# A change to a kernel

A Trainium2 kernel in raw Bass. Each change is traced through the code before it is run; then its result is given, and at the end why.

## The inputs

From the reference program:

~~~python
D_MODEL = 1024
BATCH = 1
SEQ = 256
DEPTH = 2
CHUNK = 64
N_EVEN = (DEPTH + 1) // 2
N_ODD = DEPTH // 2
EPS = 1e-6
ATT_HEADS = 8
ATT_HEAD_DIM = 64
ATT_WIDTH = ATT_HEADS * ATT_HEAD_DIM
ATT_LEFT_CHUNKS = 8
ATT_BAND = (ATT_LEFT_CHUNKS + 1) * CHUNK
ATT_MAX_REL = 128
POOL_WINDOWS = (2, 4, 8, 16)
POOL_GROUPS = 4
POOL_GROUP_DIM = 128
POOL_WIDTH = POOL_GROUPS * POOL_GROUP_DIM
SGU_BLOCK = 128
SGU_GROUPS = 4
SGU_GROUP_DIM = 128
SGU_WIDTH = SGU_GROUPS * SGU_GROUP_DIM
SB_HEADS = 8
SB_HEAD_DIM = 64
SB_WIDTH = SB_HEADS * SB_HEAD_DIM
SB_QBLOCK = 128
EVEN_IN = 3 * ATT_WIDTH + POOL_WIDTH
EVEN_MIX = ATT_WIDTH + POOL_WIDTH
ODD_IN = 2 * SGU_WIDTH + 3 * SB_WIDTH
ODD_MIX = SGU_WIDTH + SB_WIDTH
N_GROUPS = 4
N_EXP_PER_GROUP = 8
TOP_K = 2
EXPERT_FF = 256
kernel_name = "hybrid_chunk_stream_hmoe"
_drawn_inputs = setup_inputs
def setup_inputs(seed: int = 0) -> dict:
    key = jax.random.key(seed)
    ks = jax.random.split(key, 24)
    f32 = jnp.float32
    def nrm(k, shape, scale):
        return jax.random.normal(k, shape, f32) * scale
    def gain(k, shape):
        return 1.0 + 0.1 * jax.random.normal(k, shape, f32)
    G, E, F = N_GROUPS, N_EXP_PER_GROUP, EXPERT_FF
    return {
        "x": jax.random.normal(ks[0], (BATCH, SEQ, D_MODEL), f32),
        "mix_norm_even": gain(ks[1], (N_EVEN, D_MODEL)),
        "w_in_even": nrm(ks[2], (N_EVEN, D_MODEL, EVEN_IN), D_MODEL ** -0.5),
        "att_q_norm": gain(ks[3], (N_EVEN, ATT_HEAD_DIM)),
        "att_k_norm": gain(ks[4], (N_EVEN, ATT_HEAD_DIM)),
        "att_rel_bias": nrm(ks[5], (N_EVEN, ATT_HEADS, 2 * ATT_MAX_REL + 1), 0.5),
        "pool_w": nrm(ks[6], (N_EVEN, POOL_GROUPS, POOL_GROUP_DIM, POOL_GROUP_DIM), POOL_GROUP_DIM ** -0.5),
        "pool_scale": gain(ks[7], (N_EVEN, POOL_WIDTH)),
        "w_out_even": nrm(ks[8], (N_EVEN, EVEN_MIX, D_MODEL), EVEN_MIX ** -0.5),
        "mix_norm_odd": gain(ks[9], (N_ODD, D_MODEL)),
        "w_in_odd": nrm(ks[10], (N_ODD, D_MODEL, ODD_IN), D_MODEL ** -0.5),
        "sgu_v_norm": gain(ks[11], (N_ODD, SGU_WIDTH)),
        "sgu_w": nrm(ks[12], (N_ODD, SGU_GROUPS, SGU_BLOCK, SGU_BLOCK), SGU_BLOCK ** -0.5),
        "sgu_b": gain(ks[13], (N_ODD, SGU_GROUPS, SGU_BLOCK)),
        "w_out_odd": nrm(ks[14], (N_ODD, ODD_MIX, D_MODEL), ODD_MIX ** -0.5),
        "ffn_norm": gain(ks[15], (DEPTH, D_MODEL)),
        "w_router_group": nrm(ks[16], (DEPTH, D_MODEL, G), D_MODEL ** -0.5),
        "w_router_expert": nrm(ks[17], (DEPTH, D_MODEL, G * E), D_MODEL ** -0.5),
        "w_exp_gate": nrm(ks[18], (DEPTH, G, E, D_MODEL, F), D_MODEL ** -0.5),
        "w_exp_up": nrm(ks[19], (DEPTH, G, E, D_MODEL, F), D_MODEL ** -0.5),
        "w_exp_down": nrm(ks[20], (DEPTH, G, E, F, D_MODEL), F ** -0.5),
    }
def setup_inputs(seed=0):
    import zlib
    import numpy as np
    out = dict(_drawn_inputs(seed))
    spreads = {}
    factors = {}
    for name, (base, spread) in spreads.items():
        noise = np.random.default_rng([zlib.crc32(name.encode()), seed]).standard_normal(out[name].shape)
        drawn = base * np.exp(spread * noise) if base else spread * noise
        out[name] = __import__('jax').numpy.asarray(drawn.astype(out[name].dtype))
    for name, factor in factors.items():
        out[name] = (out[name] * factor).astype(out[name].dtype)
    return out
~~~

## The kernel

This version passes the check below. Parts that the changes do not touch are left out, as marked.

~~~python
from collections import namedtuple
from contextlib import ExitStack
import concourse.bass as bass
from concourse import mybir
import numpy as np
F32 = mybir.dt.float32
F32R = mybir.dt.float32r
I32 = mybir.dt.int32
U32 = mybir.dt.uint32
ALU = mybir.AluOpType
ACT = mybir.ActivationFunctionType
AX = mybir.AxisListType
P = 128
S = 256
T = S // P
D = 1024
KD = D // P
HEADS, DH = 8, 64
PAIRS = HEADS // 2
# ... lines 20 to 22 left out
GROUPS, EXPERTS, FF = 4, 8, 256
# ... lines 24 to 32 left out
EACH = 4
SLOTS = P // EACH
ALL = GROUPS * EXPERTS
QUADS = ALL // EACH
GU_CHUNKS, DOWN_CHUNKS = KD, 4
PER_QUAD = GU_CHUNKS + DOWN_CHUNKS
MOE_CHUNKS = QUADS * PER_QUAD
PROJ0, OUT0 = 0, 2 * len(EVEN_BLOCKS)
MOE0 = OUT0 + 4
PROJ1 = MOE0 + MOE_CHUNKS
# ... lines 43 to 58 left out
RING = [c for c in range(CHUNKS) if late_no(c) < 0]
SPILL_AT = 3
BEHIND = [RING[ring_no(c0 + SPILL_AT * PER_QUAD) + RAW] for c0 in MOE_C0]
C_ID, C_NTRI, C_NONE, C_LT, C_IOTA, C_EPS, C_REV = 0, 128, 256, 384, 512, 544, 545
C_GAIN = 549
C_N = 581
def hybrid_kernel(nc, x_in, stream, consts, even_pool, even_bias, even_cols, odd_sgu, odd_vgain,
                  routers, out):
    ctx = ExitStack()
    with ctx:
        def sem(name):
# ... lines 70 to 82 left out
        cst = fixed("cst", [P, C_N])
# ... lines 84 to 88 left out
        def at(name, shape, kib, dt=F32):
            return nc.alloc_sbuf_tensor_at(name, shape, dt, offset=arena + int(kib * 1024))
        late = [at(f"late{n}", [P, CH], kib) for n, kib in enumerate((36, 44, 28, 52, 60))]
        whi = at("whi", [P, SPLIT, CH], 52, F32R)
        ident = cst[:, C_ID:C_ID + P]
        negtri = cst[:, C_NTRI:C_NTRI + P]
        negones = cst[:, C_NONE:C_NONE + P]
        before = cst[:, C_LT:C_LT + P]
        iota1 = cst[:, C_IOTA:C_IOTA + SLOTS]
        eps = cst[:, C_EPS:C_EPS + 1]
        falling = cst[:, C_REV:C_REV + GROUPS]
        psum = ctx.enter_context(nc.psum_tensor("psum", [P, 8, W4], F32))
        def bank(b, n=W4):
            return psum[:, b, 0:n]
        raw_landed = [sem(f"raw_landed{i}") for i in range(RAW)]
        late_landed = [sem(f"late_landed{i}") for i in range(len(LATE[0]))]
        hi_done, lo_done, w_used = sem("hi_done"), sem("lo_done"), sem("w_used")
        x_landed, cst_landed, out_written = sem("x_landed"), sem("cst_landed"), sem("out_written")
# ... lines 107 to 110 left out
        def chunk_landed(eng, c):
            n = late_no(c)
            if n >= 0:
                eng.wait_ge(late_landed[n], 16 * (1 if c < PROJ1 else 2))
            else:
                eng.wait_ge(raw_landed[ring_no(c) % RAW], 16 * (ring_no(c) // RAW + 1))
        def load_chunk(sp, c):
            n = ring_no(c)
            if late_no(c) >= 0:
                late_free(sp, int(c >= PROJ1), late_no(c))
                sp.dma_start(chunk(c), stream[c]).then_inc(late_landed[late_no(c)], 16)
                return
            if n >= RAW:
                before_it = RING[n - RAW]
                if is_moe(before_it):
                    sp.wait_ge(moe_used, EACH * (moe_no(before_it) + 1))
                else:
                    sp.wait_ge(w_used, 2 * mixer_no(before_it) + 2)
            sp.dma_start(chunk(c), stream[c]).then_inc(raw_landed[n % RAW], 16)
        def late_free(sp, layer, n):
            if n >= 2:
                sp.wait_ge(w_used, 2 * (mixer_no((OUT0, OUT1)[layer]) + n))
# ... lines 133 to 139 stand in the diff
        def split_hi(act, c, parts=(0, 1)):
            for part in parts:
                n, cols = halves_of(c, part)
                chunk_landed(act, c)
                if n >= SPLIT:
                    act.wait_ge(w_used, 2 * (n - SPLIT) + part + 1)
                nc.scalar.copy(whi[:, n % SPLIT, cols], chunk(c)[:, cols]).then_inc(hi_done, 1)
        def split_lo(dve, c, parts=(0, 1)):
            for part in parts:
                n, cols = halves_of(c, part)
                dve.wait_ge(hi_done, 2 * n + part + 1)
                nc.vector.tensor_tensor(raw_lo[ring_no(c) % RAW][:, cols], chunk(c)[:, cols],
                                        whi[:, n % SPLIT, cols].bitcast(F32), ALU.subtract).then_inc(lo_done, 1)
        def split_ready(pe, c, part):
            pe.wait_ge(lo_done, 2 * mixer_no(c) + part + 1)
# ... lines 155 to 172 left out
        def cols_of(nb):
            return slice(nb * W4, (nb + 1) * W4)
        def square_act(act, ph, nb, h_sem, h_before):
            for t in range(T):
                n = 2 * nb + t
                act.wait_ge(h_sem, h_before + n + 1 if ph else h_before + 16)
                if ph or n:
                    act.wait_ge(norm.ssq_ready, 4 * ph + n)
                nc.scalar.activation(squared[:], h[:, t, cols_of(nb)], ACT.Square, accum_out=ssq[:, n:n + 1]
                                     ).then_inc(norm.ssq_ready, 1)
# ... lines 183 to 187 left out
        def rstd_dve(dve, ph):
            dve.wait_ge(norm.ssq_ready, 4 * (ph + 1))
# ... lines 190 to 197 stand in the diff
                    for t in range(T):
                        k = 2 * b + j
                        mm = nc.tensor.transpose(psum[:, 4 + b, j * S + t * P:j * S + (t + 1) * P],
                                                 h[:, t, k * P:(k + 1) * P], ident)
                mm.then_inc(norm.turned, 1)
# ... lines 203 to 205 left out
        def turned_hi(act, ph, hi, banks=range(4)):
            for b in banks:
                act.wait_ge(norm.turned, 4 * ph + b + 1)
                for j in range(2):
                    ins = nc.scalar.activation(hi[:, 2 * b + j, :], psum[:, 4 + b, j * S:(j + 1) * S], ACT.Copy,
                                               scale=gain_col(ph, 2 * b + j))
                ins.then_inc(norm.hi_ready, 1)
        def turned_lo(dve, ph, hi, lo, banks=range(4)):
            for b in banks:
                dve.wait_ge(norm.hi_ready, 4 * (ph // 2) + b + 1)
                for j in range(2):
                    k = 2 * b + j
                    ins = nc.vector.scalar_tensor_tensor(lo[:, k, :], psum[:, 4 + b, j * S:(j + 1) * S], gain_col(ph, k),
                                                         hi[:, k, :].bitcast(F32), ALU.mult, ALU.subtract)
                ins.then_inc(norm.lo_ready, 1)
        proj_out = [sem("proj_out0"), sem("proj_out1")]
        def project(pe, ph, layer, hi, lo, c0, nb, halves=(0, 1)):
            for kh in halves:
# ... lines 224 to 226 left out
                if nb >= 2 and kh == 0:
                    pe.wait_ge(proj_out[layer], 2 * (nb - 1))
# ... lines 229 to 237 left out
        def block_out(act, layer, c0, nb, dst, func=ACT.Copy):
            act.wait_ge(w_used, 2 * (mixer_no(c0) + 2 * nb + 2))
# ... lines 240 to 254 left out
        def residual(dve, layer, c0, nb):
            dve.wait_ge(w_used, 2 * (mixer_no(c0) + nb + 3))
# ... lines 257 to 275 left out
        ev = sems("even", "pool_c_landed", "cols_landed", "banded", "pooled_ready", "pool_done", "mixP_hi_ready",
                  "mixP_lo_ready", "bias_landed", "bias_masked", "ss_ready", "rms_ready", "qk_ready",
                  "qk_turned", "qT_ready", "scored", "biased", "nmax_ready", "probs_ready", "probs_turned",
                  "pt_act", "pt_dve", "pv_done", "att_ready", "att_turned", "mixA_hi_ready", "mixA_lo_ready")
# ... lines 280 to 302 left out
        def pool_weight_pe(pe):
            for g in range(4):
                if g % 2 == 0:
                    pe.wait_ge(ev.pooled_ready, g // 2 + 1)
                mm = nc.tensor.matmul(psum[:, 2 + g // 2, (g % 2) * S:(g % 2 + 1) * S],
                                      pool_c[:, g, 384:512], pooled[:, g, :], start=True, stop=True,
                                      skip_group_check=True)
# ... lines 310 to 330 left out
        def turn_pairs(pe, src, b0, signal):
            for t in range(T):
                for j in range(PAIRS):
                    mm = nc.tensor.transpose(psum[:, b0 + t, j * P:(j + 1) * P], src[:, t, j * P:(j + 1) * P], ident)
                mm.then_inc(signal, 1)
# ... lines 336 to 347 stand in the diff
                    if i % per == per - 1:
                        mm.then_inc(ev.scored, 1)
# ... lines 350 to 357 stand in the diff
            dve.wait_ge(ev.biased, 2 if t == 0 else 6)
            nc.vector.tensor_reduce(nmax[:, 8 * t:8 * t + 8], pb[t][:], AX.X, ALU.max, negate=True
# ... lines 360 to 375 left out
        def pt_copy(eng, signal, t, m):
# ... lines 377 to 379 left out
            copy(dst, bank(SCORES[t][m]).rearrange("p (j s) -> p j s", j=4)).then_inc(signal, 1)
# ... lines 381 to 388 left out
        def att_dve(dve, t):
            link(nc.vector.reciprocal(rinv[:, 8 * t:8 * t + 8], rsum[:, 8 * t:8 * t + 8]))
            dve.wait_ge(ev.pv_done, t + 1)
            for par in range(2):
                r = rinv[:, 8 * t + 4 * par:8 * t + 4 * par + 4]
                nc.vector.tensor_tensor(att[:, t, :].rearrange("p (i a d) -> p a i d", a=2, d=DH)[:, par],
                                        bank(4 + t).rearrange("p (i a d) -> p a i d", a=2, d=DH)[:, par],
                                        r.unsqueeze(2).to_broadcast([P, 4, DH]), ALU.mult).then_inc(ev.att_ready, 1)
# ... lines 397 to 540 left out
        hnT_hi1, hnT_lo1 = at("hnT_hi1", [P, KD, S], 0, F32R), at("hnT_lo1", [P, KD, S], 8, F32R)
# ... lines 542 to 552 left out
        od = sems("odd", "sgu_landed", "vgain_landed", "ssv_ready", "rmsv_ready", "vn_ready", "gated", "yc_ready",
                  "yc_turned", "mixC_hi_ready", "mixC_lo_ready", "qk_turned", "qT_ready", "z_done", "abs_ready",
                  "exp_ready", "ln_ready", "rest_ready", "sum_done", "stick_ready", "av_done", "mixD_hi_ready",
                  "mixD_lo_ready", "big_ready", "tril_ready")
        def odd_pool_loads(pool):
            pool.wait_ge(moe_used, EACH * (PER_QUAD * SPILL_AT + 1))
# ... lines 559 to 578 left out
        def z_pe(pe, par):
            rows = slice(64 * par, 64 * par + 64)
            z0, z1 = half_parts(z_banks)
            for i in range(PAIRS):
                nc.tensor.matmul(z0[:, i, :], kT1[rows, i, 0:P], qT1[rows, i, :], start=(i % 2 == 0), stop=False,
                                 skip_group_check=True)
            for i in range(PAIRS):
                mm = nc.tensor.matmul(z1[:, i, :], kT1[rows, i, P:S], qT1[rows, i, P:S], start=(i == 0), stop=False,
                                      skip_group_check=True)
            mm.then_inc(od.z_done, 1)
        def sum_pe(pe, par):
            z0, z1 = half_parts(z_banks)
            r0, r1 = half_parts(stick[par][:])
            pe.wait_ge(od.rest_ready, 3 * (par + 1))
# ... lines 593 to 599 left out
            for i in range(PAIRS):
                nc.tensor.matmul(z0[:, i, 0:P], bigid[:], tri[:], start=False, stop=True, skip_group_check=True)
                mm = nc.tensor.matmul(z1[:, i, :], bigid[:], tri[:], start=False, stop=True, skip_group_check=True)
            mm.then_inc(od.sum_done, 1)
# ... lines 604 to 621 stand in the diff
            turn_pairs(pe, q1_in, 4, od.qk_turned)
            odd_block(2, (0,))
# ... lines 624 to 647 left out
        def stick_act(act, par):
            soft = stick[par]
            act.wait_ge(od.z_done, par + 1)
            nc.scalar.activation(soft[:], z_banks, ACT.Abs).then_inc(od.abs_ready, 1)
            act.wait_ge(od.abs_ready, par + 1)
            nc.scalar.activation(soft[:], soft[:], ACT.Exp, scale=-1.0).then_inc(od.exp_ready, 1)
            act.wait_ge(od.exp_ready, par + 1)
            nc.scalar.activation(soft[:], soft[:], ACT.Ln, bias=1.0).then_inc(od.ln_ready, 1)
        def stick_dve(dve, par):
            rest = stick[par]
            r0, r1 = half_parts(rest[:])
            dve.wait_ge(od.ln_ready, par + 1)
            nc.vector.scalar_tensor_tensor(rest[:], z_banks, 0.0, rest[:], ALU.max, ALU.add).then_inc(od.rest_ready, 1)
            dve.wait_ge(od.rest_ready, 3 * par + 1)
            mask = before.unsqueeze(1).to_broadcast([P, 4, P])
            nc.vector.tensor_tensor(r0[:, :, 0:P], r0[:, :, 0:P], mask, ALU.mult).then_inc(od.rest_ready, 1)
            nc.vector.tensor_tensor(r1, r1, mask, ALU.mult).then_inc(od.rest_ready, 1)
        def weights_act(act, par):
# ... lines 666 to 672 stand in the diff
            dve.wait_ge(od.mixD_hi_ready, par + 1)
            nc.vector.tensor_tensor(mixD_lo[:, 2 * par:2 * par + 2, :],
                                    bank(7 - par).rearrange("p (j s) -> p j s", j=2),
# ... lines 676 to 685 stand in the diff
                split_hi(act, c)
            block_out(act, 1, PROJ1, 0, q1_in)
            split_hi(act, PROJ1 + 4)
            split_hi(act, PROJ1 + 5)
# ... lines 690 to 710 left out
            mixD_act(act, 1)
            split_hi(act, OUT1 + 3)
# ... lines 713 to 725 stand in the diff
                dve.wait_ge(od.qk_turned, t + 1)
                nc.vector.tensor_scalar(qT1[:, :, t * P:(t + 1) * P], pairs_view(4 + t), DH ** -0.5, None,
                                        ALU.mult).then_inc(od.qT_ready, 1)
            split_lo(dve, PROJ1 + 6)
# ... lines 730 to 734 left out
            for t in range(T):
                nc.vector.tensor_tensor_reduce(u_in[:, t, :], vv_in[:, t, :], vv_in[:, t, :], 1.0, 0.0,
                                               ALU.mult, ALU.add, ssv[:, t:t + 1]).then_inc(od.ssv_ready, 1)
# ... lines 738 to 741 left out
            for t in range(T):
                nc.vector.scalar_tensor_tensor(vv_in[:, t, :], vv_in[:, t, :], rsv[:, t:t + 1], vgain[:],
                                               ALU.mult, ALU.mult).then_inc(od.vn_ready, 1)
# ... lines 745 to 747 left out
            for n in range(T):
                dve.wait_ge(od.gated, n + 1)
                for g in range(4):
                    cs = slice(g * P, (g + 1) * P)
                    nc.vector.scalar_tensor_tensor(u_in[:, n, cs], psum[:, 2 + n, cs],
                                                   sgu[:, 4 * P + g:4 * P + g + 1], u_in[:, n, cs],
                                                   ALU.add, ALU.mult).then_inc(od.yc_ready, 1)
# ... lines 755 to 768 left out
        hn = at("hn", [P, T, D], 0)
        x, y = at("x", [P, KD, P], 8), at("y", [P, D], 12)
        hgT = at("hgT", [P, KD, S], 8)
        pick, pickw, pickT = at("pick", [P, T, P], 16), at("pickw", [P, T, P], 17), at("pickT", [P, S], 18)
        gate, hid, hidT = at("gate", [P, FF], 19), at("hid", [P, FF], 20), at("hidT", [P, 2, P], 21)
# ... lines 774 to 780 stand in the diff
        def by_tile(a, n):
            return rs(a, T * n).rearrange("p (t n) -> p t n", t=T)
        logits, picked = by_tile(0, LOGITS), by_tile(72, ALL)
# ... lines 784 to 798 left out
        m = sems("moe", "rw_landed", "hn_ready", "hgT_act", "hgT_dve", "logits_done", "logitsT_ready", "routed",
                 "ngmax_ready", "gsum_ready", "ediff_ready", "eexp_ready", "member_ready", "ranked", "spill_ready",
                 "pick_ready", "pickw_ready", "gathered", "x_ready", "gate_ready", "hid_ready", "hid_turned",
                 "hidT_ready", "pickT_turned", "pickT_ready", "y_ready", "scattered", "h_added")
        spill_sems = [sems(f"spill{i}", "hn_turned", "hnT_ready", "landed", "gu_done", "gate_ready", "hid_ready",
                           "hid_turned", "hidT_ready", "y_done", "h_added") for i in range(2)]
        def moe_pool_loads(pool, layer):
# ... lines 806 to 812 stand in the diff
            pe.wait_ge(m.rw_landed, 16 * (layer + 1))
            for half in range(2):
# ... lines 815 to 828 stand in the diff
            nc.tensor.matmul(psum[:, 1, 0:2 * ALL], negtri, member[:, :, :], start=True, stop=False,
                             skip_group_check=True)
            nc.tensor.matmul(psum[:, 1, 0:ALL], negones, member[:, 1, :], start=False, stop=True,
                             skip_group_check=True)
# ... lines 833 to 836 left out
        def route_act(act, layer):
# ... lines 838 to 846 left out
            for t in range(T):
                nc.scalar.activation(hn[:, t, :], h[:, t, :], ACT.Copy, scale=rstd[:, t:t + 1]
                                     ).then_inc(m.hn_ready, 1)
# ... lines 850 to 855 left out
        def route_dve(dve, layer):
            ph = 2 * layer + 1
            for b in (1, 3):
                dve.wait_ge(norm.turned, 4 * ph + b + 1)
                for j in range(2):
                    ins = nc.vector.tensor_scalar(hgT[:, 2 * b + j, :], psum[:, 4 + b, j * S:(j + 1) * S],
                                                  gain_col(ph, 2 * b + j), None, ALU.mult)
# ... lines 863 to 870 stand in the diff
            groups_of = logits[:, :, 0:GROUPS]
            link(nc.vector.tensor_reduce(gmax, groups_of, AX.X, ALU.max))
            link(nc.vector.tensor_tensor(tied, groups_of, gmax.unsqueeze(2).to_broadcast([P, T, GROUPS]), ALU.is_equal))
            link(nc.vector.tensor_tensor(tied, tied, falling.unsqueeze(1).to_broadcast([P, T, GROUPS]), ALU.mult))
# ... lines 875 to 891 left out
            nc.vector.tensor_scalar(ngmax, gmax, -1.0, None, ALU.mult).then_inc(m.ngmax_ready, 1)
# ... lines 893 to 911 left out
        def no(layer, q):
            return QUADS * layer + q
        def by_expert(ap):
            return ap.rearrange("p t (e s) -> p t e s", e=EACH)
        def of_quad(ap, q):
# ... lines 917 to 923 stand in the diff
                                    of_quad(slot1, q), ALU.is_equal).then_inc(m.pick_ready, 1)
        def pickw_dve(dve, layer, q):
            dve.wait_ge(m.pick_ready, no(layer, q) + 1)
            if no(layer, q):
                dve.wait_ge(m.pickT_turned, no(layer, q))
# ... lines 929 to 955 stand in the diff
                rows = slice(SLOTS * e, SLOTS * (e + 1))
                nc.tensor.matmul(psum[rows, b, :], lhs[:, rows], chunk(c)[:, e * W4:(e + 1) * W4], start=start,
# ... lines 958 to 969 stand in the diff
            c = MOE_C0[layer] + PER_QUAD * q + GU_CHUNKS + i
            n, j = i // 2, i % 2
            if i == 0:
                pe.wait_ge(m.hidT_ready, no(layer, q) + 1)
            if j == 0 and no(layer, q):
                pe.wait_ge(m.y_ready, 2 * (no(layer, q) - 1) + n + 1)
            chunk_landed(pe, c)
            four_pe(pe, 2 + n, hidT[:, j, :], c, j == 0, j == 1)
        def turn_pick_pe(pe, layer, q):
            pe.wait_ge(m.pickw_ready, no(layer, q) + 1)
            if q:
                pe.wait_ge(m.h_added, 4 * no(layer, q - 1) + 1)
# ... lines 982 to 984 left out
        def turn_hid_pe(pe, layer, q):
            pe.wait_ge(m.hid_ready, no(layer, q) + 1)
            for j in range(2):
# ... lines 988 to 1018 stand in the diff
                    spill_act(act, layer)
                c = moe_no(MOE_C0[layer] + PER_QUAD * q)
                act.wait_ge(moe_used, EACH * (c + GU_CHUNKS))
                if no(layer, q):
                    act.wait_ge(m.hid_ready, no(layer, q))
                nc.scalar.activation(gate[:], psum[:, 0, 0:FF], ACT.Silu).then_inc(m.gate_ready, 1)
                act.wait_ge(m.pickT_turned, no(layer, q) + 1)
                if no(layer, q):
                    act.wait_ge(m.scattered, 4 * no(layer, q))
                nc.scalar.copy(pickT[:], psum[:, 1, 0:S]).then_inc(m.pickT_ready, 1)
                act.wait_ge(m.hid_turned, no(layer, q) + 1)
                if no(layer, q):
                    act.wait_ge(moe_used, EACH * c)
                nc.scalar.copy(hidT[:], psum[:, 4, 0:2 * P].rearrange("p (j s) -> p j s", j=2)
                               ).then_inc(m.hidT_ready, 1)
# ... lines 1034 to 1041 stand in the diff
        def experts_dve(dve, layer):
            for q in range(QUADS):
                if q == SPILL_AT:
# ... lines 1045 to 1050 left out
                dve.wait_ge(m.gate_ready, no(layer, q) + 1)
                if no(layer, q):
                    dve.wait_ge(m.hid_turned, no(layer, q))
# ... lines 1054 to 1060 stand in the diff
        spill_gu, spill_down = at("spill_gu", [P, KD, W4], 52), at("spill_down", [P, 4, W4], 44)
        def spill_flag(eng, layer):
            eng.wait_ge(m.spill_ready, layer + 1)
            return eng.value_load(spill[0:1, layer:layer + 1], min_val=0, max_val=1)
        def spill_sp(sp, layer):
            flag = spill_flag(sp, layer)
            spl = spill_sems[layer]
            with sp.If(flag > 0):
                sp.wait_ge(moe_used, EACH * PER_QUAD * no(layer, SPILL_AT))
                for n in range(ALL):
                    if n:
                        sp.wait_ge(spl.y_done, 4 * n)
# ... lines 1073 to 1078 left out
                sp.wait_ge(spl.h_added, 4 * ALL)
            with sp.Else():
                pass
        def spill_pe(pe, layer):
            flag = spill_flag(pe, layer)
            spl = spill_sems[layer]
# ... lines 1085 to 1091 stand in the diff
                            k = 2 * b + j
                            mm = nc.tensor.transpose(psum[:, 4 + b, j * S + t * P:j * S + (t + 1) * P],
                                                     hn[:, t, k * P:(k + 1) * P], ident)
                    mm.then_inc(spl.hn_turned, 1)
                pe.wait_ge(spl.hnT_ready, 4)
                for n in range(ALL):
                    pe.wait_ge(spl.landed, 32 * (n + 1))
                    if n:
                        pe.wait_ge(spl.hid_ready, 2 * n)
# ... lines 1101 to 1105 left out
                    pe.wait_ge(spl.hid_ready, 2 * n + 2)
# ... lines 1107 to 1112 left out
                    for i, (t, blk, b) in enumerate(SPILL_OUT):
                        if n:
                            pe.wait_ge(spl.h_added, 4 * (n - 1) + i + 1)
# ... lines 1116 to 1119 left out
                pe.wait_ge(spl.h_added, 4 * ALL)
# ... lines 1121 to 1123 left out
        def spill_act(act, layer):
            flag = spill_flag(act, layer)
            spl = spill_sems[layer]
            with act.If(flag > 0):
# ... lines 1128 to 1133 left out
                for n in range(ALL):
                    for t in range(T):
                        act.wait_ge(spl.gu_done, 2 * n + t + 1)
                        if n:
                            act.wait_ge(spl.hid_ready, 2 * n)
# ... lines 1139 to 1144 left out
                act.wait_ge(spl.h_added, 4 * ALL)
            with act.Else():
                pass
        def spill_dve(dve, layer):
            flag = spill_flag(dve, layer)
            spl = spill_sems[layer]
            with dve.If(flag > 0):
                for n in range(ALL):
                    if n:
                        dve.wait_ge(spl.hid_turned, n)
                    for t in range(T):
                        dve.wait_ge(spl.gate_ready, 2 * n + t + 1)
                        nc.vector.scalar_tensor_tensor(hid2[:, t, :], psum[:, t, FF:2 * FF], left[:, t, n:n + 1],
                                                       gate2[:, t, :], ALU.mult, ALU.mult).then_inc(spl.hid_ready, 1)
                    for i, (t, blk, b) in enumerate(SPILL_OUT):
                        cols = slice(blk * W4, (blk + 1) * W4)
                        dve.wait_ge(spl.y_done, 4 * n + i + 1)
                        nc.vector.tensor_tensor(h[:, t, cols], bank(b), h[:, t, cols], ALU.add
                                                ).then_inc(spl.h_added, 1)
                dve.wait_ge(spl.h_added, 4 * ALL)
# ... lines 1165 to 1168 left out
        def _(sp):
            load_chunk(sp, 0)
            sp.dma_start(cst[:], consts).then_inc(cst_landed, 16)
            sp.dma_start(h[:], x_in.rearrange("a (t p) d -> p (a t) d", p=P)).then_inc(x_landed, 16)
            for c in range(1, CHUNKS):
                if c == RAW + 3:
                    sp.wait_ge(ev.pool_c_landed, 16)
# ... lines 1176 to 1186 stand in the diff
            even_pool_loads(pool)
            moe_pool_loads(pool, 0)
# ... lines 1189 to 1231 left out
def laid_out(a):
# ... lines 1233 to 1238 left out
        for nb, name in enumerate(order):
            stream[c0 + 2 * nb:c0 + 2 * nb + 2] = t[names.index(name)]
        t = tiles(w_out)
        for i, (half, nb) in enumerate(out_order):
            stream[c0 + 2 * len(order) + i] = t[nb, half]
    r = np.arange(512)
    tile, row = r // P, r % P
# ... lines 1246 to 1249 left out
    for layer, c0 in enumerate((MOE0, MOE1)):
# ... lines 1251 to 1263 left out
    return {
        "x": a["x"],
        "stream": stream,
        "consts": np.concatenate([shape_constants()[:, :C_GAIN]] + [
            a[name][i].reshape(KD, P).T for name, i in
            (("mix_norm_even", 0), ("ffn_norm", 0), ("mix_norm_odd", 0), ("ffn_norm", 1))], 1),
        "even_pool": np.concatenate([band0, band1, a["pool_w"][0].transpose(1, 0, 2)], 2),
        "even_bias": even_bias,
        "even_cols": np.concatenate([np.tile(a["att_q_norm"][0], 2)[:, None], np.tile(a["att_k_norm"][0], 2)[:, None],
                                     a["pool_scale"][0].reshape(4, P).T], 1),
        "odd_sgu": np.concatenate([a["sgu_w"][0].transpose(2, 0, 1).reshape(P, 4 * P), a["sgu_b"][0].T], 1),
        "odd_vgain": a["sgu_v_norm"][0],
        "routers": np.concatenate([a["w_router_group"], a["w_router_expert"]], 2).reshape(2, KD, P, 36)
                   .transpose(0, 2, 1, 3),
    }
def kernel(**inputs):
    import concourse.bacc as _bacc
    from concourse.bass_utils import run_bass_kernel_spmd as _run
    nc = _bacc.Bacc("TRN2", target_bir_lowering=False, num_devices=1)
    data = laid_out({k: np.asarray(v) for k, v in inputs.items()})
# ... lines 1284 to 1291 left out
~~~

## The check

Each version is built for the chip and then run in the instruction-level simulator with its race detector on. The run must end, and the outputs must be finite and agree with the reference within bounds. A version can fail by a data race, a semaphore race, a deadlock, NaN or inf, wrong values, a read of memory that it has not written, or a refusal by the build. The simulator fills memory that was never written with NaN and refuses most reads of bytes that still belong to an earlier tile.

## Change 1, to the kernel above

~~~diff
--- before.py
+++ after.py
@@ -133,7 +133,7 @@
             elif layer == 0:
                 sp.wait_ge(ev.probs_turned, 6)
             else:
-                sp.wait_ge(od.av_done, 2)
+                sp.wait_ge(od.av_done, 4)
         def halves_of(c, part):
             n = mixer_no(c)
             return n, slice(part * HALF_CH, (part + 1) * HALF_CH)
@@ -190,8 +190,8 @@
             nc.vector.tensor_tensor(ss, ssq[:, 0:2], ssq[:, 2:4], ALU.add).then_inc(norm.ss_ready, 1)
             dve.wait_ge(norm.rms_ready, ph + 1)
             nc.vector.reciprocal(rstd, rms).then_inc(norm.rstd_ready, 1)
-        def turn_pe(pe, h_sem, h_counts):
-            for b in range(4):
+        def turn_pe(pe, h_sem, h_counts, banks=range(4)):
+            for b in banks:
                 if b % 2 == 0:
                     pe.wait_ge(h_sem, h_counts[b // 2])
                 for j in range(2):
@@ -336,12 +336,13 @@
         def pairs_view(b):
             return bank(b).rearrange("p (j s) -> p j s", j=PAIRS)
         SCORES = ((4, 5), (6, 7, 0, 1))
+        SCORED = ((0, 1), (0, 2, 1, 3))
         def scores_pe(pe, t):
             n = (t + 1) * P
             per = W4 // n
-            for par in range(2):
-                rows = slice(64 * par, 64 * par + 64)
-                for i in range(PAIRS):
+            for i in range(PAIRS):
+                for par in range(2):
+                    rows = slice(64 * par, 64 * par + 64)
                     b = SCORES[t][par if t == 0 else 2 * par + i // per]
                     mm = nc.tensor.matmul(psum[:, b, (i % per) * n:(i % per + 1) * n], qT0[rows, i, t * P:(t + 1) * P],
                                           kT0[rows, i, 0:n], start=True, stop=True, skip_group_check=True)
@@ -350,8 +351,9 @@
         def softmax_dve(dve, t):
             n = (t + 1) * P
             per = W4 // n
-            for m, b in enumerate(SCORES[t]):
-                dve.wait_ge(ev.scored, (0 if t == 0 else 2) + m + 1)
+            for n_done, m in enumerate(SCORED[t]):
+                b = SCORES[t][m]
+                dve.wait_ge(ev.scored, (0 if t == 0 else 2) + n_done + 1)
                 view = pb[t][:, m * per:(m + 1) * per, :]
                 nc.vector.tensor_tensor(view, bank(b).rearrange("p (j k) -> p j k", k=n), view, ALU.add
                                         ).then_inc(ev.biased, 1)
@@ -604,18 +606,19 @@
         def av_pe(pe, par):
             pe.wait_ge(od.stick_ready, par + 1)
             a0, a1 = half_parts(stick[par][:])
-            for i in range(PAIRS):
+            for i in (0, 2, 1, 3):
                 hd = 2 * i + par
                 dst = psum[64 * (i // 2):64 * (i // 2) + 64, 7 - par, (i % 2) * S:(i % 2 + 1) * S]
                 nc.tensor.matmul(dst, v1_in[:, 0, hd * DH:(hd + 1) * DH], a0[:, i, :], start=True, stop=False,
                                  skip_group_check=True)
                 mm = nc.tensor.matmul(dst[:, P:S], v1_in[:, 1, hd * DH:(hd + 1) * DH], a1[:, i, :],
                                       start=False, stop=True, skip_group_check=True)
-            mm.then_inc(od.av_done, 1)
+                if i % 2:
+                    mm.then_inc(od.av_done, 1)
         def odd_pe(pe):
             def odd_block(nb, halves=(0, 1)):
                 project(pe, 2, 1, hnT_hi1, hnT_lo1, PROJ1, nb, halves)
-            turn_pe(pe, m.h_added, (4 * QUADS - 2, 4 * QUADS))
+            turn_pe(pe, m.h_added, (4 * QUADS - 2, 4 * QUADS), (2, 3))
             odd_block(0)
             odd_block(1)
             pe.wait_ge(proj_out[1], 2)
@@ -666,7 +669,7 @@
             act.wait_ge(od.sum_done, par + 1)
             nc.scalar.activation(stick[par][:], z_banks, ACT.Exp).then_inc(od.stick_ready, 1)
         def mixD_act(act, par):
-            act.wait_ge(od.av_done, par + 1)
+            act.wait_ge(od.av_done, 2 * par + 2)
             nc.scalar.copy(mixD_hi[:, 2 * par:2 * par + 2, :], bank(7 - par).rearrange("p (j s) -> p j s", j=2)
                            ).then_inc(od.mixD_hi_ready, 1)
         def mixD_dve(dve, par):
@@ -676,10 +679,11 @@
                                     mixD_hi[:, 2 * par:2 * par + 2, :].bitcast(F32), ALU.subtract
                                     ).then_inc(od.mixD_lo_ready, 1)
         def odd_act(act):
+            turned_hi(act, 2, hnT_hi1, (0, 1))
             split_hi(act, PROJ1)
+            square_act(act, 2, 0, m.h_added, 4 * QUADS - 4)
+            turned_hi(act, 2, hnT_hi1, (2, 3))
             split_hi(act, PROJ1 + 1)
-            square_act(act, 2, 0, m.h_added, 4 * QUADS - 4)
-            turned_hi(act, 2, hnT_hi1)
             square_act(act, 2, 1, m.h_added, 4 * QUADS - 4)
             rms_act(act, 2)
             for c in range(PROJ1 + 2, PROJ1 + 4):
@@ -713,13 +717,14 @@
             square_act(act, 3, 0, res_added[1], 0)
             square_act(act, 3, 1, res_added[1], 0)
         def odd_dve(dve):
+            turned_lo(dve, 2, hnT_hi1, hnT_lo1, (0, 1))
+            h_dve(dve, 0, QUADS - 1, (2, 3))
+            split_lo(dve, PROJ1)
+            turned_lo(dve, 2, hnT_hi1, hnT_lo1, (2, 3))
+            split_lo(dve, PROJ1 + 1)
+            rstd_dve(dve, 2)
             nc.vector.tensor_scalar(bigid[:], ident, -NEG, None, ALU.mult).then_inc(od.big_ready, 1)
             nc.vector.tensor_copy(tri[:], negtri).then_inc(od.big_ready, 1)
-            split_lo(dve, PROJ1)
-            turned_lo(dve, 2, hnT_hi1, hnT_lo1, (0, 1))
-            split_lo(dve, PROJ1 + 1)
-            turned_lo(dve, 2, hnT_hi1, hnT_lo1, (2, 3))
-            rstd_dve(dve, 2)
             for c in range(PROJ1 + 2, PROJ1 + 6):
                 split_lo(dve, c)
             for t in range(T):
@@ -774,7 +779,7 @@
         rw = at("rw", [P, KD, 36], 22)
         top_idx = at("top_idx", [P, T, 8], 23.5, U32)
         LOGITS = GROUPS + ALL
-        logitsT = at("logitsT", [LOGITS, S], 24)
+        logitsT = at("logitsT", [64 + LOGITS, S], 24)
         r_small = at("r_small", [P, 704], 25)
         def rs(a, n):
             return r_small[:, a:a + n]
@@ -806,7 +811,7 @@
             if layer == 0:
                 pool.wait_ge(ev.pv_done, 2)
             else:
-                pool.wait_ge(od.av_done, 2)
+                pool.wait_ge(od.av_done, 4)
             pool.dma_start(rw[:], routers[layer]).then_inc(m.rw_landed, 16)
         def route_pe(pe, layer):
             turn_pe(pe, res_added[layer], (2, 4))
@@ -815,14 +820,19 @@
                 pe.wait_ge(m.hgT_act, 2 * layer + half + 1)
                 pe.wait_ge(m.hgT_dve, 2 * layer + half + 1)
                 for k in range(4 * half, 4 * half + 4):
-                    mm = nc.tensor.matmul(psum[0:LOGITS, 0, 0:S], rw[:, k, :], hgT[:, k, :], start=(k == 0),
-                                          stop=(k == KD - 1))
-            mm.then_inc(m.logits_done, 1)
+                    at_row = 64 * (k % 2)
+                    mm = nc.tensor.matmul(psum[at_row:at_row + LOGITS, 0, 0:S], rw[:, k, :], hgT[:, k, :],
+                                          start=(k < 2), stop=(k >= KD - 2))
+                    if k >= KD - 2:
+                        mm.then_inc(m.logits_done, 1)
             keep_warm_pe(2)
             pe.wait_ge(m.logitsT_ready, layer + 1)
             for t in range(T):
-                mm = nc.tensor.transpose(psum[:, 2, LOGITS * t:LOGITS * (t + 1)], logitsT[:, t * P:(t + 1) * P],
-                                         ident[0:LOGITS, 0:LOGITS])
+                for at_row in (0, 64):
+                    rows = slice(at_row, at_row + LOGITS)
+                    mm = nc.tensor.matmul(psum[:, 2, LOGITS * t:LOGITS * (t + 1)], logitsT[rows, t * P:(t + 1) * P],
+                                          ident[rows, rows], start=(at_row == 0), stop=(at_row == 64),
+                                          skip_group_check=True)
             mm.then_inc(m.routed, 1)
             keep_warm_pe(6)
             pe.wait_ge(m.member_ready, layer + 1)
@@ -863,8 +873,8 @@
                 ins.then_inc(m.hgT_dve, 1)
             rstd_dve(dve, ph)
             dve.wait_ge(norm.rstd_ready, ph + 1)
-            dve.wait_ge(m.logits_done, layer + 1)
-            nc.vector.tensor_copy(logitsT[:], psum[0:LOGITS, 0, 0:S]).then_inc(m.logitsT_ready, 1)
+            dve.wait_ge(m.logits_done, 2 * (layer + 1))
+            nc.vector.tensor_copy(logitsT[:], psum[0:64 + LOGITS, 0, 0:S]).then_inc(m.logitsT_ready, 1)
             dve.wait_ge(m.routed, layer + 1)
             link(nc.vector.tensor_tensor(logits, psum[:, 2, 0:T * LOGITS].rearrange("p (t n) -> p t n", t=T),
                                          rstd.unsqueeze(2).to_broadcast([P, T, LOGITS]), ALU.mult))
@@ -917,7 +927,7 @@
             return ap[:, :, EACH * q:EACH * q + EACH].unsqueeze(3).to_broadcast([P, T, EACH, SLOTS])
         def pick_dve(dve, layer, q):
             if no(layer, q):
-                dve.wait_ge(m.gathered, 2 * no(layer, q))
+                dve.wait_ge(m.gathered, gathers(layer, q))
                 dve.wait_ge(m.pickw_ready, no(layer, q))
             nc.vector.tensor_tensor(by_expert(pick[:]),
                                     iota1.unsqueeze(1).unsqueeze(1).to_broadcast([P, T, EACH, SLOTS]),
@@ -929,27 +939,37 @@
             nc.vector.tensor_tensor(by_expert(pickw[:]), by_expert(pick[:]), of_quad(comb, q), ALU.mult
                                     ).then_inc(m.pickw_ready, 1)
         GATHER = (5, 6)
-        def gather_pe(pe, layer, q):
-            pe.wait_ge(m.pick_ready, no(layer, q) + 1)
-            if q == 0:
-                pe.wait_ge(m.hn_ready, 2 * (layer + 1))
-            if q > 1:
-                pe.wait_ge(m.h_added, 4 * no(layer, q - 1))
-            for half, b in enumerate(GATHER):
-                for kk in range(4):
-                    k = 4 * half + kk
+        GATHER_FIRST = (5, 6, 7, 4)
+        def gathers(layer, q):
+            return layer * (4 + 2 * (QUADS - 1)) + (0 if q == 0 else 4 + 2 * (q - 1))
+        def gather_banks(q):
+            return GATHER_FIRST if q == 0 else GATHER
+        def gather_pe(pe, layer, q, parts):
+            per = KD // len(gather_banks(q))
+            if parts[0] == 0:
+                pe.wait_ge(m.pick_ready, no(layer, q) + 1)
+                if q == 0:
+                    pe.wait_ge(m.hn_ready, 2 * (layer + 1))
+                if q > 1:
+                    pe.wait_ge(m.h_added, 4 * no(layer, q - 1))
+            for part in parts:
+                for kk in range(per):
+                    k = per * part + kk
                     for t in range(T):
-                        mm = nc.tensor.matmul(psum[:, b, kk * P:(kk + 1) * P], hn[:, t, k * P:(k + 1) * P],
-                                              pick[:, t, :], start=(t == 0), stop=(t == 1), skip_group_check=True)
+                        mm = nc.tensor.matmul(psum[:, gather_banks(q)[part], kk * P:(kk + 1) * P],
+                                              hn[:, t, k * P:(k + 1) * P], pick[:, t, :], start=(t == 0), stop=(t == 1),
+                                              skip_group_check=True)
                 mm.then_inc(m.gathered, 1)
         def x_dve(dve, layer, q):
             if no(layer, q):
                 dve.wait_ge(moe_used, EACH * (PER_QUAD * (no(layer, q) - 1) + GU_CHUNKS))
-            for half, b in enumerate(GATHER):
-                dve.wait_ge(m.gathered, 2 * no(layer, q) + half + 1)
-                n = C_GAIN + KD * (2 * layer + 1) + 4 * half
-                nc.vector.tensor_tensor(x[:, 4 * half:4 * half + 4, :], bank(b).rearrange("p (k s) -> p k s", k=4),
-                                        cst[:, n:n + 4].unsqueeze(2).to_broadcast([P, 4, P]), ALU.mult
+            per = KD // len(gather_banks(q))
+            for part, b in enumerate(gather_banks(q)):
+                dve.wait_ge(m.gathered, gathers(layer, q) + part + 1)
+                n = C_GAIN + KD * (2 * layer + 1) + per * part
+                nc.vector.tensor_tensor(x[:, per * part:per * (part + 1), :],
+                                        bank(b, per * P).rearrange("p (k s) -> p k s", k=per),
+                                        cst[:, n:n + per].unsqueeze(2).to_broadcast([P, per, P]), ALU.mult
                                         ).then_inc(m.x_ready, 1)
         def four_pe(pe, b, lhs, c, start, stop):
             for e in range(EACH):
@@ -958,12 +978,11 @@
                                  stop=stop).then_inc(moe_used, 1)
         def gate_up_pe(pe, layer, q, k):
             c = MOE_C0[layer] + PER_QUAD * q + k
-            if k == 0:
-                pe.wait_ge(m.x_ready, 2 * no(layer, q) + 1)
-                if no(layer, q):
-                    pe.wait_ge(m.hid_ready, no(layer, q))
-            if k == 4:
-                pe.wait_ge(m.x_ready, 2 * no(layer, q) + 2)
+            per = KD // len(gather_banks(q))
+            if k % per == 0:
+                pe.wait_ge(m.x_ready, gathers(layer, q) + k // per + 1)
+            if k == 0 and no(layer, q):
+                pe.wait_ge(m.hid_ready, no(layer, q))
             chunk_landed(pe, c)
             four_pe(pe, 0, x[:, k, :], c, k == 0, k == KD - 1)
         def down_pe(pe, layer, q, i):
@@ -988,31 +1007,38 @@
                 mm = nc.tensor.transpose(psum[:, 4, j * P:(j + 1) * P], hid[:, j * P:(j + 1) * P], ident)
             mm.then_inc(m.hid_turned, 1)
         SCATTER = ((0, 0, 1), (1, 0, 5), (0, 1, 7), (1, 1, 6))
-        def scatter_pe(pe, layer, q):
+        def scatter_pe(pe, layer, q, parts=range(4)):
             pe.wait_ge(m.pickT_ready, no(layer, q) + 1)
-            for n, (t, blk, b) in enumerate(SCATTER):
+            for n in parts:
+                t, blk, b = SCATTER[n]
                 if n % 2 == 0:
                     pe.wait_ge(m.y_ready, 2 * no(layer, q) + blk + 1)
                 if n == 1 and q < QUADS - 1:
-                    pe.wait_ge(m.x_ready, 2 * no(layer, q + 1) + 2)
+                    pe.wait_ge(m.x_ready, gathers(layer, q + 2))
                 nc.tensor.matmul(bank(b), pickT[:, t * P:(t + 1) * P], y[:, blk * W4:(blk + 1) * W4], start=True,
                                  stop=True).then_inc(m.scattered, 1)
         def experts_pe(pe, layer):
-            gather_pe(pe, layer, 0)
+            gather_pe(pe, layer, 0, (0,))
             for q in range(QUADS):
                 if q == SPILL_AT:
                     spill_pe(pe, layer)
                 for k in range(GU_CHUNKS):
                     gate_up_pe(pe, layer, q, k)
+                    if q == 0 and k % 2 == 0 and k < 6:
+                        gather_pe(pe, layer, 0, (k // 2 + 1,))
                     if k == 1 and q:
                         scatter_pe(pe, layer, q - 1)
                 if q < QUADS - 1:
-                    gather_pe(pe, layer, q + 1)
+                    gather_pe(pe, layer, q + 1, (0, 1))
                 turn_pick_pe(pe, layer, q)
                 turn_hid_pe(pe, layer, q)
                 for i in range(DOWN_CHUNKS):
                     down_pe(pe, layer, q, i)
-            scatter_pe(pe, layer, QUADS - 1)
+                    if q == QUADS - 1 and i == 1:
+                        scatter_pe(pe, layer, q, (0, 1))
+                    if q == QUADS - 1 and i == 2 and layer == 0:
+                        turn_pe(pe, m.h_added, (4 * QUADS - 2, 4 * QUADS), (0, 1))
+            scatter_pe(pe, layer, QUADS - 1, (2, 3))
         def experts_act(act, layer):
             for q in range(QUADS):
                 if q == SPILL_AT:
@@ -1034,8 +1060,9 @@
                 for n in range(2):
                     act.wait_ge(moe_used, EACH * (c + GU_CHUNKS + 2 * n + 2))
                     nc.scalar.copy(y[:, n * W4:(n + 1) * W4], bank(2 + n)).then_inc(m.y_ready, 1)
-        def h_dve(dve, layer, q):
-            for n, (t, blk, b) in enumerate(SCATTER):
+        def h_dve(dve, layer, q, parts=range(4)):
+            for n in parts:
+                t, blk, b = SCATTER[n]
                 dve.wait_ge(m.scattered, 4 * no(layer, q) + n + 1)
                 cols = slice(blk * W4, (blk + 1) * W4)
                 nc.vector.tensor_tensor(h[:, t, cols], bank(b), h[:, t, cols], ALU.add).then_inc(m.h_added, 1)
@@ -1054,7 +1081,7 @@
                 nc.vector.tensor_tensor(hid[:], psum[:, 0, FF:2 * FF], gate[:], ALU.mult).then_inc(m.hid_ready, 1)
                 if q < QUADS - 1:
                     x_dve(dve, layer, q + 1)
-            h_dve(dve, layer, QUADS - 1)
+            h_dve(dve, layer, QUADS - 1, (0, 1) if layer == 0 else range(4))
         hnT = at("hnT", [P, KD, S], 28)
         gate2, hid2 = at("gate2", [P, T, FF], 36), at("hid2", [P, T, FF], 38)
         hidT2 = at("hidT2", [P, T, 2, P], 40)
@@ -1085,7 +1112,7 @@
             with pe.If(flag > 0):
                 pe.wait_ge(m.h_added, 4 * no(layer, SPILL_AT - 1))
                 pe.wait_ge(m.y_ready, 2 * no(layer, SPILL_AT))
-                pe.wait_ge(m.x_ready, 2 * no(layer, SPILL_AT) + 2)
+                pe.wait_ge(m.x_ready, gathers(layer, SPILL_AT + 1))
                 for b in range(4):
                     for j in range(2):
                         for t in range(T):
@@ -1176,11 +1203,13 @@
                 if c in BEHIND:
                     spill_sp(sp, BEHIND.index(c))
                 load_chunk(sp, c)
-            for nb in range(2):
-                sp.wait_ge(m.h_added, 2 * 4 * QUADS - 2 + 2 * nb)
-                sp.dma_start(out.rearrange("a (t p) d -> p (a t) d", p=P)[:, :, cols_of(nb)], h[:, :, cols_of(nb)]
-                             ).then_inc(out_written, 16)
-            sp.wait_ge(out_written, 32)
+            out_tiles = out.rearrange("a (t p) d -> p (a t) d", p=P)
+            sp.wait_ge(m.h_added, 2 * 4 * QUADS - 2)
+            sp.dma_start(out_tiles[:, :, cols_of(0)], h[:, :, cols_of(0)]).then_inc(out_written, 16)
+            for t in range(T):
+                sp.wait_ge(m.h_added, 2 * 4 * QUADS - 1 + t)
+                sp.dma_start(out_tiles[:, t, cols_of(1)], h[:, t, cols_of(1)]).then_inc(out_written, 16)
+            sp.wait_ge(out_written, 48)
         @block.gpsimd
         def _(pool):
             nc.gpsimd.memset(zeros[:].bitcast(F32), 0.0).then_inc(zeros_ready, 1)
~~~

### Trace

1. Hunks in order.
   - late_free: od.av_done 2→4.
   - turn_pe gains `banks`.
   - scores_pe swaps its loops; softmax_dve follows SCORED.
   - av_pe: order 0,2,1,3 and two increments per call; mixD_act waits 2*par+2; moe_pool_loads waits 4.
   - odd_pe turns only banks (2,3); odd_act and odd_dve are reordered, h_dve parts (2,3) move into odd_dve, bigid/tri move later.
   - logitsT grows to 100 partitions; router logits split over rows 0 and 64 of bank 0; the transpose becomes two accumulating matmuls in bank 2; logits_done counts two per layer.
   - gather for q=0 uses banks 5,6,7,4 in four parts, counted by `gathers`.
   - scatter in parts; an early turn_pe inside experts_pe.
   - output in three DMAs, out_written 48.

2. Scores. t=0: n=128, per=4, banks 4 and 5 by par; increments come at i=3 for par 0 then par 1, SCORED (0,1). t=1: n=256, per=2: i=1 finishes m=0 (bank 6) then m=2 (bank 0); i=3 finishes m=1 (bank 7) then m=3 (bank 1). SCORED is (0,2,1,3), waits 3..6. Adjacent matmuls now sit in different row tiles, but always in different banks. The counts match.

3. av. Each (i) pair starts and ends before the next. i=1 with start=True clears the bits of quadrants 0-1 after i=0 is finished; i=2 and i=3 lie in quadrants 2-3. Increments fall at i=1 and i=3: 2 per par, 4 total. By the Trainium skill's TensorE page, matmuls complete in program order, so value 2*par+2 covers all four. The printed waiters all moved to 4 or 2*par+2.

4. Router logits. k even goes to psum[0:36], k odd to psum[64:100]; start at k=0,1, stop at k=6,7. Do two open groups in bank 0 clear each other? M=36 rounds to quadrants 0-1 and 2-3, disjoint under the PSUM page's zero-region rule, and four_pe already keeps four such groups open without skip_group_check. logits_done is +2 per layer, and DVE waits 2*(layer+1).

5. DVE copies psum[0:100, 0, 0:256] into logitsT. Who wrote rows 36..63? The t=1 scores fill bank 0 over all 128 partitions and 512 columns earlier, so those bytes hold finite old values. They land in logitsT rows 36..63, which no reader takes: the matmuls read rows 0:36 and 64:100 only. logitsT is 1 KiB per partition at 24, ending at r_small's 25.

6. Transposing matmuls: out = logitsT[rows].T @ ident[rows, rows], with ident[64:100, 64:100] an identity on the same partitions as lhsT. start at row 0, accumulate at row 64; t=1's start clears only bits after t=0 is complete. The sum of the even-k and odd-k halves is the logits. Suspicion: row tiles 0 and 64 both write bank 2, back to back; the PSUM page says different row tiles may not touch one bank at once, and no wait separates them. The page also states that matmuls start and complete in order, yet it measures collisions for different row tiles. In the value model the two are sequential instructions of one queue; whether the race detector models row-tile overlap inside one engine is not shown. This remains open as a risk.

7. gathers: (0,0)=0, (0,1)=4, (0,2)=6, (0,8)=18=(1,0). Part p of q=0 increments gathered to p+1, x_dve waits p+1. gate_up for q=0 has per=2: k=0,2,4,6 wait x_ready 1..4. Parts 1,2,3 are issued after k=0,2,4, each before the k that needs it: no cycle. q=1: per=4, k=0 waits 5, k=4 waits 6. scatter n=1 at q=6 waits gathers(8)=18, which is q=7's x. pick_dve at q waits gathers(q): every gather of q-1. spill_pe at q=3 waits gathers(4)=10, q=3's second part. All consistent.

8. Banks for the first gather: 4..7 held the turned h, read through hgT_act/hgT_dve, both awaited by the logits matmuls earlier on PE. Bank 4 in part 3 is read before x_ready 4, which k=6 awaits before turn_hid writes bank 4. x at 8..12 KiB overwrites hgT; DVE already waited for logits_done. Closed.

9. End of layer 0, q=7. After down i=1, scatter parts (0,1): y_ready 15 comes from ACT after down i=0,1, already issued. Banks 1 and 5: bank 1's pickT is guarded by pickT_ready; no gather for q=8 uses bank 5, and q=7's x was awaited by gate_up. The DVE reads of q=6's scatter lie in omitted lines 1045-1050 or nearby, but turn_hid_pe's wait on hid_ready covers them. After down i=2, turn_pe waits h_added 30; DVE's h_dve parts (0,1) produce 29 and 30 from scattered 29 and 30. Bank 4's hid is closed by hidT_ready, bank 5 by h_added 30. It reads h columns 0..511 only, while later DVE writes go to columns 512..1023. down i=3 then proceeds; scatter (2,3) waits y_ready 16.

10. Odd start. ACT: turned_hi(0,1) waits turned 9,10 and writes 0..4 KiB over hn, whose last gather precedes the turn on PE. DVE: turned_lo(0,1) writes 8..12 KiB over x, whose last gate_up also precedes. Then h_dve(2,3) waits scattered 31,32; only after that does turned_lo(2,3) write 12..16 KiB, which is y. Scattered 32 is the last y read. Would turned_lo(2,3) without that wait race? It does not apply: the wait stands first.

11. Cycle check: PE turn (2,3) waits h_added 32, from DVE after turned_lo(0,1), which needs ACT's turned_hi(0,1), which needs only turned 10. split_hi(PROJ1) precedes square_act, which needs 29 and 30. ACT turned_hi(2,3) needs turned 12. split_lo(PROJ1+1) follows ACT's split. rstd_dve waits ssq_ready 12, given after h_added 32. bigid/tri move later on DVE, with big_ready still counting 2; its waiter is in omitted lines. No cycle appears.

12. Output: h_added 62 covers both blk 0 tiles; 63 is (t=0, blk 1), 64 is (t=1, blk 1), matching SCATTER. Three DMAs of 16 give 48. For layer 1, h_dve runs all four parts and no early turn is issued.

13. Weighing. No count, overlap or value fault follows from the printed lines. The riskiest new data access is turned_lo(2,3) over y, closed by h_dve's wait on scattered 32. The remaining doubt is step 6's two row tiles in bank 2, a possible bank conflict rather than a certain one. The forecast is a pass.

Verdict before the run: it passes the check (chance of passing: 70 in 100).

### Result

The version failed with a data race.

~~~text
PsumBankConflict: PSUM bank conflict (core 0): PE WRITE(psum) and the earlier PE WRITE(psum) both use PSUM bank 2, partitions 0-31, and nothing orders them: the earlier instruction is PE instruction #451 and engine PE is only synchronized with PE instructions through #448. PSUM collision: two Tensor Engine matmuls from different row tiles (stationary operands at SBUF partitions 0 and 64, tiling mode 64x128) write the same PSUM bank quadrant (partitions 0-127 and 0-127) without ordering. The PE array runs different row tiles of one tiling mode concurrently; on trn2 this is NRT error 1004 (PSUM_COLLISION) at 4 or more fp32 columns per matmul and silently wrong sums at 1-2 columns.
Prior Instruction I-1354 :  PE Matmult wait:S[moe_logitsT_ready]>=1 out=[dt.float32@psum_set+1024:[[4096, 128], [1, 36]]] in=[dt.float32@cst_82_set:[[581, 36], [1, 36]], dt.float32@logitsT_143_set:[[256, 36], [1, 128]]] start_tensor_calc=True stop_tensor_calc=False tile_size=(64, 128) tile_position=(0, 0) 
Current Instruction I-1355 :  PE Matmult out=[dt.float32@psum_set+1024:[[4096, 128], [1, 36]]] in=[dt.float32@cst_82_set+37248:[[581, 36], [1, 36]], dt.float32@logitsT_143_set+16384:[[256, 36], [1, 128]]] start_tensor_calc=False stop_tensor_calc=True tile_size=(64, 128) tile_position=(64, 0) 
~~~

## Trying a fix

Step 6 found this hazard: I-1354 (tile position 0) and I-1355 (tile position 64) write bank 2, partitions 0-31 included, unordered. Each change of `at_row` needs completion ordering; grouping both `t` values by row tile leaves one change, guarded by one semaphore wait.

~~~diff
--- before.py
+++ after.py
@@ -805,5 +805,5 @@
                  "ngmax_ready", "gsum_ready", "ediff_ready", "eexp_ready", "member_ready", "ranked", "spill_ready",
                  "pick_ready", "pickw_ready", "gathered", "x_ready", "gate_ready", "hid_ready", "hid_turned",
-                 "hidT_ready", "pickT_turned", "pickT_ready", "y_ready", "scattered", "h_added")
+                 "hidT_ready", "pickT_turned", "pickT_ready", "y_ready", "scattered", "h_added", "even_turned")
         spill_sems = [sems(f"spill{i}", "hn_turned", "hnT_ready", "landed", "gu_done", "gate_ready", "hid_ready",
                            "hid_turned", "hidT_ready", "y_done", "h_added") for i in range(2)]
@@ -828,10 +828,14 @@
             keep_warm_pe(2)
             pe.wait_ge(m.logitsT_ready, layer + 1)
-            for t in range(T):
-                for at_row in (0, 64):
-                    rows = slice(at_row, at_row + LOGITS)
+            for at_row in (0, 64):
+                rows = slice(at_row, at_row + LOGITS)
+                if at_row:
+                    pe.wait_ge(m.even_turned, layer + 1)
+                for t in range(T):
                     mm = nc.tensor.matmul(psum[:, 2, LOGITS * t:LOGITS * (t + 1)], logitsT[rows, t * P:(t + 1) * P],
-                                          ident[rows, rows], start=(at_row == 0), stop=(at_row == 64),
+                                          ident[rows, rows], start=(at_row == 0 and t == 0), stop=(at_row == 64),
                                           skip_group_check=True)
+                if at_row == 0:
+                    mm.then_inc(m.even_turned, 1)
             mm.then_inc(m.routed, 1)
             keep_warm_pe(6)
~~~

The wait puts both row-0 writes before either row-64 write. Only the first matmul clears bank 2: the second `t` overwrites its clear columns, and the row-64 pair adds to both. The new semaphore rises once per layer, before its wait, so it cannot close a cycle. Its cost in the semaphore total is likely harmless. A later bank or memory race in the reordered expert code could still have been hidden. Chance of passing: 77 in 100.

The patched version passed the check.

The run confirms that one wait between the row-0 pair and the row-64 pair is enough for the check; the patched version was not run on a chip. The patch cures the fault and keeps the split router sums. It gives up any overlap between the two row tiles in these four matmuls. The shared clear, `start=(at_row == 0 and t == 0)`, was tested only together with the wait. The printed code shows no other place to mend.

## Why change 1 failed

The deciding rule is on the Trainium skill's PSUM page: different row tiles may not access one PSUM bank at the same time, and software has to synchronise them. Before the change each `t` had one transpose with all its contraction rows in one row tile, so no second row tile wrote bank 2 here.

A run of the failing version on the chip would be expected to fail too: the PSUM page measures error 1004 at four or more fp32 columns for two row tiles of one mode in one bank and quadrant, and here there are 36. No chip run of this kernel is shown.

The trace in hindsight. Step 6 went wrong. It found the exact pair and quoted the rule, then set it aside: "In the value model the two are sequential instructions of one queue". It weighed in-order start and completion against that rule and left the question open as a risk. Step 13 then called the conflict "possible" rather than certain, and its sentence that no overlap fault follows from the printed lines is false. The printed loop shows contraction rows that start at 0 and 64, one bank, 36 columns and no wait between the two writes. That was enough to settle the case.

Step 5 holds on values: rows 36 to 63 reach no reader in the failing version, and the patched version keeps the same narrow reads.

Step 4's quadrant reasoning stands, since `at_row` there moves the output's column tile; that differs from step 6, where it moves the row tile. Step 2 noticed the row-tile question for the scores and closed it properly by distinct banks, and the same test applied to bank 2 fails at once.

To carry over. When two matmuls write one PSUM bank and quadrant with no wait between them, whether they accumulate or write disjoint columns, check whether their stationary operands lie in different row tiles of one tiling mode; program order on TensorE is then not enough.
